# A change to a kernel

A Trainium2 kernel in Tile. Each change is traced through the code before it is run; then its result is given, and at the end why.

## The inputs

From the reference program:

~~~python
D_MODEL = 1024
BATCH = 1
SEQ = 1024
DEPTH = 1
CTX_LEN = 256
GRID_W = 64
GLA_HEADS = 4
GLA_DK = 128
GLA_DV = 256
GLA_KW = GLA_HEADS * GLA_DK
GLA_VW = GLA_HEADS * GLA_DV
GATE_RANK = 16
GATE_NORM = 16.0
CHUNK = 64
ROPE_BASE = 10000.0
POOL_WINDOWS = (2, 4, 8, 16)
POOL_GROUPS = 4
POOL_W = D_MODEL
POOL_GW = POOL_W // POOL_GROUPS
EPS = 1e-6
IN_SPLITS = (GLA_KW, GLA_KW, GLA_VW, GLA_VW, GATE_RANK, GATE_RANK, POOL_W, POOL_W, D_MODEL, D_MODEL)
D_IN = 2 * GLA_KW + 2 * GLA_VW + 2 * GATE_RANK + 2 * POOL_W + 2 * D_MODEL
kernel_name = "hybrid_gla_pool_prefix_dit"
_drawn_inputs = setup_inputs
def setup_inputs(seed: int = 0) -> dict:
    key = jax.random.key(seed)
    ks = jax.random.split(key, 24)
    f32 = jnp.float32
    nrm = lambda k, s, sc: jax.random.normal(k, s, f32) * sc
    return {
        "x": nrm(ks[0], (BATCH, SEQ, D_MODEL), 1.0),
        "c": nrm(ks[1], (BATCH, D_MODEL), 1.0),
        "ctx": nrm(ks[2], (BATCH, CTX_LEN, D_MODEL), 1.0),
        "c_ctx": nrm(ks[3], (D_MODEL,), 1.0),
        "w_mod": nrm(ks[4], (DEPTH, D_MODEL, 3 * D_MODEL), D_MODEL ** -0.5),
        "b_mod": nrm(ks[5], (DEPTH, 3 * D_MODEL), 0.01),
        "norm_g": 1.0 + nrm(ks[6], (DEPTH, D_MODEL), 0.1),
        "w_in": nrm(ks[7], (DEPTH, D_MODEL, D_IN), D_MODEL ** -0.5),
        "w_gate_up_f": nrm(ks[8], (DEPTH, GATE_RANK, GLA_KW), GATE_RANK ** -0.5),
        "b_gate_f": jax.random.uniform(ks[9], (DEPTH, GLA_KW), f32, 1.0, 5.0),
        "w_gate_up_b": nrm(ks[10], (DEPTH, GATE_RANK, GLA_KW), GATE_RANK ** -0.5),
        "b_gate_b": jax.random.uniform(ks[11], (DEPTH, GLA_KW), f32, 1.0, 5.0),
        "gla_norm_g": 1.0 + nrm(ks[12], (DEPTH, GLA_DV), 0.1),
        "w_pool": nrm(ks[13], (DEPTH, POOL_GROUPS, POOL_GW, POOL_GW), POOL_GW ** -0.5),
        "pool_scale": 1.0 + nrm(ks[14], (DEPTH, POOL_W), 0.1),
        "w_branch_a": nrm(ks[15], (DEPTH, GLA_VW, D_MODEL), GLA_VW ** -0.5),
        "w_branch_b": nrm(ks[16], (DEPTH, POOL_W, D_MODEL), POOL_W ** -0.5),
        "w_out": nrm(ks[17], (DEPTH, D_MODEL, D_MODEL), D_MODEL ** -0.5),
        "final_norm_g": 1.0 + nrm(ks[18], (D_MODEL,), 0.1),
    }
def setup_inputs(seed=0):
    import zlib
    import numpy as np
    out = dict(_drawn_inputs(seed))
    spreads = {}
    factors = {'b_mod': 4.914}
    for name, (base, spread) in spreads.items():
        noise = np.random.default_rng([zlib.crc32(name.encode()), seed]).standard_normal(out[name].shape)
        drawn = base * np.exp(spread * noise) if base else spread * noise
        out[name] = __import__('jax').numpy.asarray(drawn.astype(out[name].dtype))
    for name, factor in factors.items():
        out[name] = (out[name] * factor).astype(out[name].dtype)
    return out
~~~

## The kernel

This version passes the check below.

~~~python
from contextlib import ExitStack, nullcontext
import numpy as np
import concourse.bass as bass
import concourse.tile as tile
from concourse import mybir
from concourse._compat import with_exitstack
F32 = mybir.dt.float32
F32R = mybir.dt.float32r
U8 = mybir.dt.uint8
AF = mybir.ActivationFunctionType
ALU = mybir.AluOpType
P = 128
D = 1024
KT = D // P
L = 1024
LC = 256
NH = 4
HALF = 512
CPH = HALF // P
INV_NORM = 1.0 / 16.0
EPS = 1e-6
LEVELS = (64, 32, 16, 8, 4, 2, 1)
WINDOWS = (2, 4, 8, 16)
PAD = 8
O_Q, O_K, O_V, O_ZA, O_LR, O_UB, O_ZB, O_GA, O_GB = 0, 512, 1024, 2048, 3072, 3104, 4128, 5152, 6176
R_C, R_CC, R_BSH, R_BSC, R_NG, R_PS, R_BF, R_BB, R_GG, N_ROWS = 0, 8, 16, 24, 32, 40, 48, 52, 56, 58
C_ID, C_ONE, C_M, C_CNT, N_CONST = 0, 128, 256, 258, 284
BUFS = dict(h=32, wr=2, wh=4, wl=4, z=2, t8=1, lr=5, s2=8, sw=2, v=8, qk=8, bx=1, A=2, kt=2, S=6, S0=4, on=1,
            dec=4, r2=4)
BANKS = dict(pj=3, sc=2, o=1, st=1, tr=1)
@with_exitstack
def hybrid_kernel(ctx: ExitStack, tc: tile.TileContext, x, ctx_in, rows, w_mod, b_gate_row,
                  w_in, w_up_f, w_up_b, w_pool, w_a, w_b, w_out, fin_g, consts, masks, rope, out):
    nc = tc.nc
    sb = ctx.enter_context(tc.tile_pool(name="sb", bufs=1))
    ps = ctx.enter_context(tc.tile_pool(name="ps", bufs=1, space=bass.MemoryType.PSUM))
    dr = ctx.enter_context(tc.tile_pool(name="dr", bufs=1, space=bass.MemoryType.DRAM))
    n_tiles = [0]
    def T(tag, shape, dt=F32):
        n_tiles[0] += 1
        return sb.tile(shape, dt, name=f"{tag}_{n_tiles[0]}", tag=tag, bufs=BUFS[tag])
    def PT(tag):
        n_tiles[0] += 1
        return ps.tile([P, HALF], F32, name=f"p{tag}_{n_tiles[0]}", tag=tag, bufs=BANKS[tag])
    def const(name, shape, dt=F32):
        return sb.tile(shape, dt, name=name)
    def act(out, in_, func=AF.Copy, **kw):
        return nc.scalar.activation(out, in_, func, **kw)
    def tt(out, a, b, op):
        return nc.vector.tensor_tensor(out=out, in0=a, in1=b, op=op)
    def ts(out, a, s1, op0, s2=None, op1=None):
        if op1 is None:
            return nc.vector.tensor_scalar(out=out, in0=a, scalar1=s1, scalar2=None, op0=op0)
        return nc.vector.tensor_scalar(out=out, in0=a, scalar1=s1, scalar2=s2, op0=op0, op1=op1)
    def stt(out, a, s, b, op0, op1):
        return nc.vector.scalar_tensor_tensor(out=out, in0=a, scalar=s, in1=b, op0=op0, op1=op1)
    def mm(out, lhsT, rhs, start, stop):
        return nc.tensor.matmul(out, lhsT=lhsT, rhs=rhs, start=start, stop=stop)
    def load(out, in_):
        return nc.sync.dma_start(out=out, in_=in_)
    def split(hi, lo, src):
        act(hi, src)
        tt(lo, src, hi.bitcast(F32), ALU.subtract)
    def chunks(ap, n=P):
        return ap.rearrange("p (c n) -> p c n", n=n)
    cst = const("cst", [P, N_CONST])
    load(cst, consts)
    ident = cst[:, C_ID:C_ID + P]
    ones = cst[:, C_ONE:C_ONE + P]
    m_lo = cst[:, C_M:C_M + 1]
    m_sgn = cst[:, C_M + 1:C_M + 2]
    rows_sb = T("on", [N_ROWS, P])
    load(rows_sb, rows)
    cols = const("cols", [P, N_ROWS])
    pcol = PT("tr")
    nc.tensor.transpose(pcol[:, :N_ROWS], rows_sb, ident[:N_ROWS, :N_ROWS])
    silc = const("silc", [P, KT, 2])
    act(silc.rearrange("p k s -> p s k"), chunks(pcol[:, R_C:R_C + 16], KT), AF.Silu)
    act(cols, pcol[:, :N_ROWS])
    b1 = const("b1", [P, KT])
    ts(b1, cols[:, R_BSC:R_BSC + KT], 1.0, ALU.add)
    mhalf = const("mhalf", [P, 1])
    nc.vector.memset(mhalf, -0.5)
    msk = const("msk", [P, len(LEVELS), P], U8)
    pow_in = const("pow_in", [P, 10])
    rstd0 = const("rstd0", [P, 10])
    ssq = const("ssq", [P, 10, 2])
    junk = T("A", [P, HALF])
    xs = [None] * 10
    def load_x(t):
        tag = "S0" if t < 2 else "v" if t < 6 else "qk"
        loaded.append(t)
        src = ctx_in[t * P:(t + 1) * P] if t < 2 else x[(t - 2) * P:(t - 1) * P]
        xs[t] = [T(tag, [P, HALF]) for dh in range(2)]
        for dh in range(2):
            load(xs[t][dh], src[:, dh * HALF:(dh + 1) * HALF])
    def normalise(t):
        for dh in range(2):
            act(junk, xs[t][dh], AF.Square, accum_out=ssq[:, t, dh:dh + 1])
        tt(pow_in[:, t:t + 1], ssq[:, t, 0:1], ssq[:, t, 1:2], ALU.add)
        ts(pow_in[:, t:t + 1], pow_in[:, t:t + 1], 1.0 / D, ALU.mult, EPS, ALU.add)
        nc.gpsimd.tensor_tensor(out=rstd0[:, t:t + 1], in0=pow_in[:, t:t + 1], in1=mhalf, op=ALU.pow)
        for dh in range(2):
            ts(xs[t][dh], xs[t][dh], rstd0[:, t:t + 1], ALU.mult)
    def low_rank_weights():
        wraw = T("wr", [P, KT, 32])
        load(wraw, w_in[:, O_LR:O_LR + 32].rearrange("(k p) n -> p k n", p=P))
        wlh, wll = T("wh", [P, KT, 32], F32R), T("wl", [P, KT, 32], F32R)
        split(wlh, wll, wraw)
        wlr = T("z", [P, KT, 2, 2, 2, 16], F32R)
        for d in range(2):
            for part, srcw in enumerate((wlh, wll)):
                for rep in range(2):
                    act(wlr[:, :, d, part, rep, :], srcw[:, :, d * 16:(d + 1) * 16].bitcast(F32))
        wup = T("wr", [P, HALF])
        for rep in range(4):
            load(wup[rep * 16:(rep + 1) * 16], w_up_f)
            load(wup[64 + rep * 16:64 + (rep + 1) * 16], w_up_b)
        wup_hi, wup_lo = T("lr", [P, HALF], F32R), T("lr", [P, HALF], F32R)
        split(wup_hi, wup_lo, wup)
        return wlr, wup_hi, wup_lo
    sA = const("sA", [P, KT, 2])
    shA = const("shA", [P, KT, 2])
    pmt = PT("o")
    sil4 = const("sil4", [P, KT, 4])
    nc.gpsimd.memset(sil4, 0.0)
    act(sil4[:, :, 0:2], silc)
    cs4 = const("cs4", [P, KT, 4], F32R)
    split(cs4[:, :, 0:2], cs4[:, :, 2:4], silc)
    def modulate(kt, t0, n, c, ptag):
        pt = PT(ptag)
        for i in range(n // P):
            nc.tensor.transpose(pt[:, i * P:(i + 1) * P],
                                xs[t0 + i][kt // 4][:, (kt % 4) * P:(kt % 4 + 1) * P], ident)
        return pt[:, :n], sA[:, kt, c:c + 1], shA[:, kt, c:c + 1]
    hH = [[None] * KT for _ in range(2)]
    hL = [[None] * KT for _ in range(2)]
    def split_rows(kt, t0, n, c, hi, lo):
        pt, sc_c, sh_c = modulate(kt, t0, n, c, ("sc", "pj")[kt % 2])
        hf = T("s2", [P, n])
        if kt % 2:
            act(hf, pt, AF.Identity, scale=sc_c, bias=sh_c)
            act(hi, hf)
        else:
            act(hi, pt, AF.Identity, scale=sc_c, bias=sh_c)
            ts(hf, pt, sc_c, ALU.mult, sh_c, ALU.add)
        tt(lo, hf, hi.bitcast(F32), ALU.subtract)
    def latent_rows(g, kts):
        for kt in kts:
            hH[g][kt], hL[g][kt] = T("h", [P, HALF], F32R), T("h", [P, HALF], F32R)
            split_rows(kt, 2 + g * 4, HALF, 0, hH[g][kt], hL[g][kt])
    hcH, hcL = [None] * KT, [None] * KT
    def context_rows():
        for kt in range(KT):
            if kt % 2 == 0:
                hc2, lc2 = T("S", [P, 2, LC], F32R), T("v", [P, 2, LC], F32R)
            hcH[kt], hcL[kt] = hc2[:, kt % 2, :], lc2[:, kt % 2, :]
            split_rows(kt, 0, LC, 1, hcH[kt], hcL[kt])
    token_tiles = [2, 3, 4, 5, 0, 1, 6, 7, 8, 9]
    loaded = []
    for b in range(4):
        s_, half_ = b % 2, b // 2
        c0 = s_ * D + half_ * HALF
        pm = PT("st" if b % 2 else "tr")
        if b == 2:
            wlr, wup_hi, wup_lo = low_rank_weights()
        for kt in range(KT):
            w = T("h", [P, HALF])
            load(w, w_mod[kt * P:(kt + 1) * P, c0:c0 + HALF])
            if kt % 2 == 1 and token_tiles and b * KT + kt in (1, 3, 5, 7, 17, 19, 21, 23, 25, 27):
                load_x(token_tiles.pop(0))
                normalise(loaded[-1])
            if kt % 2 == 0:
                mm(pm[:4], sil4[:, kt, :], w, kt == 0, kt == KT - 1)
                continue
            hi, lo = T("wh", [P, HALF], F32R), T("wl", [P, HALF], F32R)
            split(hi, lo, w)
            mm(pm[:4], cs4[:, kt, :], hi, kt == 0, False)
            mm(pm[:4], cs4[:, kt, :], lo, False, kt == KT - 1)
        mrow = T("on", [4, HALF])
        act(mrow, pm[:4])
        for i in range(4):
            nc.tensor.transpose(pmt[:, b * 16 + i * 4:b * 16 + i * 4 + 4], mrow[:, i * P:(i + 1) * P], ident[:4, :4])
        mv = chunks(pmt[:, b * 16:b * 16 + 16], 4)
        ks = slice(half_ * 4, half_ * 4 + 4)
        col4 = lambda ap: chunks(ap, 1).to_broadcast([P, 4, 2])
        if s_ == 0:
            tt(shA[:, ks, :], mv[:, :, 2:4], col4(cols[:, R_BSH + half_ * 4:R_BSH + half_ * 4 + 4]), ALU.add)
            tt(shA[:, ks, :], shA[:, ks, :], mv[:, :, 0:2], ALU.add)
        else:
            tt(sA[:, ks, :], mv[:, :, 2:4], col4(b1[:, ks]), ALU.add)
            tt(sA[:, ks, :], sA[:, ks, :], mv[:, :, 0:2], ALU.add)
            tt(sA[:, ks, :], sA[:, ks, :], col4(cols[:, R_NG + half_ * 4:R_NG + half_ * 4 + 4]), ALU.mult)
        if b == 1:
            latent_rows(0, range(4))
    for t in token_tiles:
        load_x(t)
    for t in token_tiles:
        normalise(t)
    ahead = [False]
    def wslot(src, shape, col_scale=None):
        _, nk, n = shape
        per = HALF // n
        parts = []
        with tc.high_priority() if ahead[0] else nullcontext():
            raw = T("wr", shape)
            load(raw, src)
            if col_scale is not None:
                tt(raw, raw, col_scale.rearrange("p (k n) -> p k n", k=1).to_broadcast(shape), ALU.mult)
            for k0 in range(0, nk, per):
                kn = min(per, nk - k0)
                hi, lo = T("wh", [P, kn, n], F32R), T("wl", [P, kn, n], F32R)
                split(hi, lo, raw[:, k0:k0 + kn, :])
                parts += [(hi[:, i, :], lo[:, i, :]) for i in range(kn)]
        return parts
    def wcols(w, c0, n=P):
        return w[:, c0:c0 + n].rearrange("(k p) n -> p k n", p=P)
    def wquad(w, c0, col_scale=None):
        parts = []
        for kh in range(2):
            src = w[kh * HALF:(kh + 1) * HALF, c0:c0 + 256]
            parts += wslot(src.rearrange("(k p) n -> p k n", p=P), [P, 4, 256], col_scale)
        return parts
    def proj_t(w, rhs_hi, rhs_lo, n):
        pt = PT("pj")
        nk = len(w)
        for k in range(nk):
            whi, wlo = w[k]
            mm(pt[:, :n], whi, rhs_hi[k], k == 0, False)
            mm(pt[:, :n], whi, rhs_lo[k], False, False)
            mm(pt[:, :n], wlo, rhs_hi[k], False, k == nk - 1)
        return pt
    def proj_n(w, lhs_hi, lhs_lo, tok):
        pt = PT("pj")
        for k in range(KT):
            whi, wlo = w[k]
            mm(pt[:, :256], lhs_hi[k][:, tok], whi, k == 0, False)
            mm(pt[:, :256], lhs_hi[k][:, tok], wlo, False, False)
            mm(pt[:, :256], lhs_lo[k][:, tok], whi, False, k == KT - 1)
        return pt
    R = [None] * 3
    def low_rank(seg, rh, rl):
        n = LC if seg == 0 else HALF
        pt = PT("pj")
        for k in range(KT):
            wl_k = wlr[:, k].rearrange("p d a r n -> p (d a r n)")
            mm(pt[:, :n], wl_k, rh[k], k == 0, False)
            mm(pt[:, :n], wl_k, rl[k], False, k == KT - 1)
        hi_t, t_t = T("sw", [P, HALF], F32R), T("sw", [P, HALF])
        act(hi_t[:, :n], pt[:, :n])
        act(t_t[:, :n], pt[:, :n], scale=m_lo)
        R[seg] = T("lr", [P, HALF], F32R)
        stt(R[seg][:, :n], hi_t[:, :n].bitcast(F32), m_sgn, t_t[:, :n], ALU.mult, ALU.add)
    def gate_in(pt, h, d, seg, n):
        rr = R[seg][64 * d:64 * d + 64, :n]
        for i, w in enumerate((wup_hi, wup_lo)):
            mm(pt, w[64 * d:64 * d + 64, h * P:(h + 1) * P], rr, i == 0, i == 1)
        return cols[:, R_BF + 4 * d + h:R_BF + 4 * d + h + 1]
    def scan(out, src, init):
        nc.vector.tensor_tensor_scan(out=out, data0=ones[:, :out.shape[-1]], data1=src, initial=init,
                                     op0=ALU.mult, op1=ALU.add)
    S0 = [None] * NH
    def ctx_gates():
        e = [T("z", [P, 2, 2, LC]) for _ in range(2)]
        xm = T("bx", [P, 2, 2, 2, LC])
        xm = [xm[:, i] for i in range(2)]
        for h in range(NH):
            pt = PT("o")
            for d in range(2):
                pd = pt[:, d * LC:(d + 1) * LC]
                bcol = gate_in(pd, h, d, 0, LC)
                act(e[h // 2][:, h % 2, d, :], pd, AF.Abs, bias=bcol)
                ts(xm[h // 2][:, h % 2, d, :], pd, bcol, ALU.add, 0.0, ALU.min)
        for t in e:
            act(t, t, AF.Exp, scale=-1.0)
        for t in e:
            act(t, t, AF.Ln, bias=1.0)
        for h in range(NH):
            ls, eh = xm[h // 2][:, h % 2], e[h // 2][:, h % 2]
            tt(ls, ls, eh, ALU.subtract)
            for c in range(2):
                c0, c1 = c * P, (c + 1) * P
                scan(eh[:, 0, c0:c1], ls[:, 0, c0:c1], eh[:, 0, c0 - 1:c0] if c else 0.0)
            scan(eh[:, 1, 1:P], ls[:, 1, 0:P - 1], 0.0)
            scan(eh[:, 1, P:LC], ls[:, 1, P - 1:LC - 1], eh[:, 1, P - 1:P])
        for t in e:
            nc.gpsimd.memset(t[:, :, 1, 0:1], 0.0)
        return [e[h // 2][:, h % 2] for h in range(NH)]
    def transpose_k(src, tag):
        pt = PT("tr")
        for i in range(CPH):
            nc.tensor.transpose(pt[:, i * P:(i + 1) * P], src[i], ident)
        kT = T(tag, [P, CPH, P])
        act(kT, chunks(pt))
        return kT
    def ctx_k(wk):
        kc = T("s2", [P, LC])
        act(kc, proj_t(wk, hcH, hcL, LC)[:, :LC])
        return kc
    def ctx_v(wv):
        vc = T("S", [P, 2, 256])
        for t in range(2):
            act(vc[:, t, :], proj_n(wv, hcH, hcL, slice(t * P, (t + 1) * P))[:, :256])
        return vc
    def weights_k(h):
        return wslot(wcols(w_in, O_K + h * P), [P, KT, P])
    def weights_v(h):
        return wquad(w_in, O_V + h * 256)
    def ctx_state(h, kc, vc):
        bc, xc = e_ctx[h][:, 0, :], e_ctx[h][:, 1, :]
        kk = T("kt", [P, 2, LC])
        tt(kk[:, 0, :], bc[:, LC - 1:LC].to_broadcast([P, LC]), bc, ALU.subtract)
        act(kk[:, 0, :], kk[:, 0, :], AF.Exp, scale=INV_NORM)
        act(kk[:, 1, :], xc, AF.Exp, scale=INV_NORM)
        tt(kk, kk, kc.rearrange("p (d n) -> p d n", d=1).to_broadcast([P, 2, LC]), ALU.mult)
        kT = transpose_k([kk[:, d, t * P:(t + 1) * P] for d in range(2) for t in range(2)], "on")
        pt = PT("st")
        for d in range(2):
            for c in range(2):
                mm(pt[:, d * 256:(d + 1) * 256], kT[:, d * 2 + c, :], vc[:, c, :], c == 0, c == 1)
        S0[h] = T("S0", [P, 2, 256])
        act(S0[h], chunks(pt, 256))
    def rope_apply(pt, hf, scale):
        q = T("qk", [P, HALF])
        act(q, pt, scale=scale)
        sw = T("sw", [P, HALF])
        for a in range(2):
            for b in range(2):
                o = a * 64 + b * 32
                i = a * 64 + (1 - b) * 32
                load(sw[o:o + 32], q[i:i + 32])
        sl = slice(hf * HALF, (hf + 1) * HALF)
        tt(q, q, cosT[:, sl], ALU.mult)
        tt(sw, sw, sinT[:, sl], ALU.mult)
        tt(q, q, sw, ALU.add)
        return q
    def head_v(h, st):
        wv = weights_v(h)
        for t in range(8):
            if t % 2 == 0:
                vt = T("v", [P, 2, 256])
            pt = proj_n(wv, hH[t // CPH], hL[t // CPH], slice((t % CPH) * P, (t % CPH + 1) * P))
            act(vt[:, t % 2, :], pt[:, :256])
            st["v"].append(vt[:, t % 2, :])
        return wv
    def head_k(h, st):
        wk = weights_k(h)
        for hf in range(2):
            st["k"][hf] = rope_apply(proj_t(wk, hH[hf], hL[hf], HALF), hf, 1.0)
        return wk
    def head_q(h, st):
        wq = wslot(wcols(w_in, O_Q + h * P), [P, KT, P])
        for hf in range(2):
            st["q"][hf] = rope_apply(proj_t(wq, hH[hf], hL[hf], HALF), hf, float(P) ** -0.5)
    def new_head():
        return {"q": [None, None], "k": [None, None], "v": []}
    DEC_OFF = {2: 0, 4: 256, 8: 384, 16: 448, 32: 480, 64: 496, 128: 504}
    N_DEC = 508
    def outer(t, n):
        return t.rearrange("p (g f n) -> p g f n", f=4, n=n)[:, :, 0:4:3, :]
    def inner(t, n):
        return t.rearrange("p (g f n) -> p g f n", f=4, n=n)[:, :, 1:3, :]
    def level(t, hl):
        t = t.rearrange("p n d -> p (n d)").rearrange("p (g x) -> p g x", x=4 * hl)[:, :, 1:4 * hl - 1]
        return t.rearrange("p g (s r) -> p g s r", s=2)[:, :, :, 0:2 * hl - 1:2]
    def gates(h):
        both = T("bx", [P, 2, 2, HALF])
        e, one = [both[:, hf] for hf in range(2)], [None, None]
        for hf in (1, 0):
            one[hf] = [T("s2", [P, HALF]) for _ in range(2)]
            for d in range(2):
                pt = PT(('o', 'tr', 'sc', 'sc')[2 * hf + d])
                bcol = gate_in(pt, h, d, hf + 1, HALF)
                for t in range(2):
                    a = 0 if d != t else 1
                    src = chunks(pt, 2)[:, :, t:t + 1]
                    act(chunks(e[hf][:, a, :], 2)[:, :, t:t + 1], src, AF.Abs, bias=bcol)
                    ts(chunks(one[hf][a], 2)[:, :, t:t + 1], src, bcol, ALU.add, 0.0, ALU.min)
        act(both, both, AF.Exp, scale=-1.0)
        act(both, both, AF.Ln, bias=1.0)
        for hf in (1, 0):
            for a in range(2):
                tt(one[hf][a], one[hf][a], e[hf][:, a, :], ALU.subtract)
            src = one[hf]
            for hl in (2, 4, 8, 16, 32, 64, 128):
                n = HALF // hl
                dst = [e[hf][:, a, DEC_OFF[hl]:DEC_OFF[hl] + n] for a in range(2)]
                for a in range(2):
                    tt(dst[a].rearrange("p (g f n) -> p g f n", f=2, n=1), outer(src[a], 1), inner(src[1 - a], 1),
                       ALU.add)
                src = dst
        for hf in (1, 0):
            for a in range(2):
                act(one[hf][a], one[hf][a], AF.Exp, scale=INV_NORM)
        act(both[:, :, :, :N_DEC], both[:, :, :, :N_DEC], AF.Exp, scale=INV_NORM)
        return one, e
    def level_scores(hl, A, q, k):
        pl = PT("sc")
        n = P // (2 * hl)
        for c in range(CPH):
            mm(pl[:, c * P:(c + 1) * P], k[:, c * P:(c + 1) * P], level(q, hl)[:, c * n:(c + 1) * n], True, True)
        li = LEVELS.index(hl)
        nc.vector.copy_predicated(A, msk[:, li:li + 1, :].to_broadcast([P, CPH, P]), chunks(pl))
    def double_q(hl, t, dec):
        t = level(t, hl)
        dec = dec.rearrange("p (g s n) -> p g s n", s=2, n=1)[:, :, ::-1, :]
        tt(t, t, dec.to_broadcast([P, HALF // (2 * hl), 2, hl]), ALU.mult)
    def double_k(hl, cur, rest, dec):
        shape = [P, HALF // (4 * hl), 2, hl]
        new = T("s2", [P, HALF])
        (nc.vector.tensor_copy if hl < 1 else act)(inner(new, hl), inner(rest, hl))
        tt(outer(new, hl), outer(cur, hl), inner(dec, 1).to_broadcast(shape), ALU.mult)
        tt(inner(rest, hl), inner(cur, hl), outer(dec, 1).to_broadcast(shape), ALU.mult)
        return new
    def head_scores(h, st, decays):
        one, e = decays
        res = [None, None]
        for hf in (1, 0):
            q, k = st["q"][hf], st["k"][hf]
            A = T("A", [P, CPH, P])
            pd = PT("sc")
            for c in range(CPH):
                cs = slice(c * P, (c + 1) * P)
                mm(pd[:, cs], k[:, cs], q[:, cs], True, True)
            stt(A, chunks(pd), 2.0, ident.rearrange("p (c n) -> p c n", c=1).to_broadcast([P, CPH, P]),
                ALU.mult, ALU.mult)
            qd = T("z", [P, L + 2 * PAD])[:, :L].rearrange("p (n d) -> p n d", d=2)
            q2 = q.rearrange("p (g s n) -> p g s n", s=2, n=1)
            tt(level(qd, 1), q2, one[hf][0].rearrange("p (g s n) -> p g s n", s=2, n=1), ALU.mult)
            tt(qd.rearrange("p (g s) d -> p g (s d)", s=2)[:, :, 0:4:3], chunks(q, 2), chunks(one[hf][1], 2), ALU.mult)
            ck = k
            dec = one[hf]
            for hl in LEVELS[::-1]:
                level_scores(hl, A, qd, ck)
                ck = double_k(hl, ck, k, dec[0])
                double_q(hl, qd, dec[1])
                dec = [e[hf][:, a, DEC_OFF[2 * hl]:DEC_OFF[2 * hl] + HALF // (2 * hl)] for a in range(2)]
            dc = T("dec", [P, 2, CPH])
            act(dc, e[hf][:, :, DEC_OFF[P]:N_DEC])
            by_chunk = []
            for c in range(CPH):
                cs, o = slice(c * P, (c + 1) * P), c % 2
                by_chunk.append((qd[:, cs, 0], qd[:, cs, 1], (ck, k)[o][:, cs], (k, ck)[o][:, cs],
                                 dc[:, 1 - o, c:c + 1], dc[:, o, c:c + 1]))
            res[hf] = A, list(zip(*by_chunk))
        return res
    def gla(h, st, decays):
        v = st["v"]
        ST = [T("S", [P, 2, 256]) for _ in range(6)]
        slots = [t[:, i, :] for t in ST for i in range(2)]
        Sb = slots[:7] + [S0[h][:, 1, :]]
        Sf = [S0[h][:, 0, :]] + slots[7:11] + slots[:3]
        scores = head_scores(h, st, decays)
        for hf in (1, 0):
            _, (_, _, _, kb, _, db) = scores[hf]
            kT = transpose_k(kb, "kt")
            for c in range(CPH - 1, -1, -1):
                ch = hf * CPH + c
                if ch == 0:
                    continue
                if c % 2 == 1:
                    pt = chunks(PT("st"), 256)
                mm(pt[:, c % 2, :], kT[:, c, :], v[ch], True, True)
                stt(Sb[ch - 1], Sb[ch], db[c], pt[:, c % 2, :], ALU.mult, ALU.add)
        for hf in range(2):
            A, (qf, qb, kf, _, df, _) = scores[hf]
            kT = transpose_k(kf, "kt")
            for c in range(CPH):
                ch = hf * CPH + c
                if ch == 7:
                    continue
                if c % 2 == 0:
                    pt = chunks(PT("st"), 256)
                mm(pt[:, c % 2, :], kT[:, c, :], v[ch], True, True)
                stt(Sf[ch + 1], Sf[ch], df[c], pt[:, c % 2, :], ALU.mult, ALU.add)
            for cp in range(2):
                po = chunks(PT(('o', 'sc', 'tr', 'o')[2 * hf + cp]), 256)
                on = T(('sw', 'sw', 'A', 'on')[2 * hf + cp], [P, 2, 256])
                r2 = T("r2", [P, 3, 2])
                for j in range(2):
                    c = cp * 2 + j
                    ch = hf * CPH + c
                    mm(po[:, j, :], A[:, c, :], v[ch], True, False)
                    mm(po[:, j, :], qf[c], Sf[ch], False, False)
                    mm(po[:, j, :], qb[c], Sb[ch], False, True)
                    act(on[:, j, :], po[:, j, :], AF.Square, accum_out=r2[:, 0, j:j + 1])
                ts(r2[:, 1, :], r2[:, 0, :], 1.0 / 256, ALU.mult, EPS, ALU.add)
                nc.gpsimd.tensor_tensor(out=r2[:, 2, :], in0=r2[:, 1, :], in1=mhalf.to_broadcast([P, 2]), op=ALU.pow)
                for j in range(2):
                    act(on[:, j, :], po[:, j, :], scale=r2[:, 2, j:j + 1])
                c0 = hf * CPH + cp * 2
                load(o_dram[h][c0:c0 + 2].rearrange("c p n -> p c n"), on)
    msk_f = T("bx", [P, len(LEVELS), P])
    load(msk_f, masks)
    nc.vector.tensor_copy(msk, msk_f)
    rope_t = T("t8", [P, 2, L])
    load(rope_t, rope)
    cosT, sinT = rope_t[:, 0, :], rope_t[:, 1, :]
    latent_rows(0, range(4, KT))
    low_rank(1, hH[0], hL[0])
    context_rows()
    low_rank(0, hcH, hcL)
    latent_rows(1, range(0, KT))
    low_rank(2, hH[1], hL[1])
    e_ctx = ctx_gates()
    st = new_head()
    wk = head_k(0, st)
    kc = ctx_k(wk)
    head_q(0, st)
    decays = gates(0)
    wv = head_v(0, st)
    ctx_state(0, kc, ctx_v(wv))
    ahead[0] = True
    for h in range(1, NH):
        ctx_state(h, ctx_k(weights_k(h)), ctx_v(weights_v(h)))
    o_dram = [dr.tile([KT, P, 256], F32, name=f"o{h}") for h in range(NH)]
    ga_dram = [dr.tile([P, L], F32, name=f"ga{i}") for i in range(2 * NH)]
    for h in range(NH):
        gla(h, st, decays)
        if h + 1 < NH:
            st = new_head()
            decays = gates(h + 1)
            head_k(h + 1, st)
            head_q(h + 1, st)
            head_v(h + 1, st)
    def pool_gate(g):
        zb = [[None, None], [None, None]]
        for m in range(2):
            wz = wslot(wcols(w_in, O_ZB + g * 256 + m * P), [P, KT, P])
            for hf in range(2):
                zb[m][hf] = T("qk", [P, HALF])
                act(zb[m][hf], proj_t(wz, hH[hf], hL[hf], HALF), AF.Silu)
        return zb
    OPS = ("R11", "T2", "T3", "T1", "R21", "T4", "R22")
    gb_dram = [{n: dr.tile([P, HALF], F32, name=f"gb{g}_{n}") for n in OPS} for g in range(4)]
    cnt0 = [C_CNT + sum(WINDOWS[:g]) - g for g in range(4)]
    def pool_pad():
        u = T("t8", [P, 2, L + 2 * PAD])
        nc.gpsimd.memset(u[:, :, :PAD], 0.0)
        nc.gpsimd.memset(u[:, :, PAD + L:], 0.0)
        return u
    def pool_u(g):
        u = pool_pad()
        for m in range(2):
            wu = wslot(wcols(w_in, O_UB + g * 256 + m * P), [P, KT, P])
            for hf in range(2):
                act(u[:, m, PAD + hf * HALF:PAD + (hf + 1) * HALF], proj_t(wu, hH[hf], hL[hf], HALF))
        return u
    def pool_diff(g, u):
        w = WINDOWS[g]
        half = w // 2
        s = [T("z", [P, L + 2 * PAD]) for _ in range(2)]
        a, b = 1, PAD + L + 7
        tt(s[0][:, a:b], u[:, a - 1:b - 1], u[:, a:b], ALU.add)
        cur, step = 0, 1
        while step * 2 < w:
            a, b = a + step, b - step
            tt(s[1 - cur][:, a:b], s[cur][:, a - step:b - step], s[cur][:, a + step:b + step], ALU.add)
            cur, step = 1 - cur, step * 2
        sv = s[cur][:, PAD:PAD + L]
        for c0, n, t0 in ((cnt0[g], half, 0), (cnt0[g] + half, half - 1, L - half + 1)):
            if n:
                tt(sv[:, t0:t0 + n], sv[:, t0:t0 + n], cst[:, c0:c0 + n], ALU.mult)
        stt(sv, sv, 1.0 / w, u[:, PAD:PAD + L], ALU.mult, ALU.subtract)
        res = []
        for hf in range(2):
            res.append((T("s2", [P, HALF], F32R), T("s2", [P, HALF], F32R)))
            split(*res[hf], sv[:, hf * HALF:(hf + 1) * HALF])
        return res
    def block_values(g, r11, r12, r22, r21):
        dst = gb_dram[g]
        load(dst["R11"], r11)
        load(dst["R22"], r22)
        load(dst["R21"], r21)
        tt(r11, r12, r11, ALU.subtract)
        load(dst["T1"], r11)
        tt(r12, r22, r12, ALU.subtract)
        load(dst["T3"], r12)
        tt(r22, r22, r11, ALU.subtract)
        load(dst["T2"], r22)
        tt(r21, r21, r22, ALU.subtract)
        load(dst["T4"], r21)
    def pool_mix(g, d, zb):
        wp = wslot(w_pool[g].rearrange("(k p) n -> p k n", p=P), [P, 2, 256])
        for m in range(2):
            kt = 2 * g + m
            wpm = [tuple(t[:, m * P:(m + 1) * P] for t in pair) for pair in wp]
            for hf in range(2):
                pt = proj_t(wpm, [d[i][hf][0] for i in range(2)], [d[i][hf][1] for i in range(2)], HALF)
                z_ = zb[m][hf]
                stt(z_, pt, cols[:, R_PS + kt:R_PS + kt + 1], z_, ALU.mult, ALU.mult)
        block_values(g, zb[0][0], zb[0][1], zb[1][1], zb[1][0])
    half_tile = {}
    def slot2(tag, dt=F32R):
        if tag in ("t8", "bx"):
            if (tag, dt) in half_tile:
                row = half_tile.pop((tag, dt))[:, 1, :]
            else:
                half_tile[tag, dt] = T(tag, [P, 2, L + (2 * PAD if tag == "t8" else 0)], dt)
                row = half_tile[tag, dt][:, 0, :]
            return row[:, :HALF], row[:, HALF:L]
        if tag == "z":
            big = T("z", [P, L + 2 * PAD], dt)
            return big[:, :HALF], big[:, HALF:L]
        return T(tag, [P, HALF], dt), T(tag, [P, HALF], dt)
    def half(ap, hf):
        return ap[:, hf * HALF:(hf + 1) * HALF]
    def f(t):
        return t.bitcast(F32)
    def block_operands(o, val):
        def put(n, v):
            if n not in o:
                o[n] = slot2(tags[n])
                split(*o[n], v)
        r11, r12, r22, r21, tags = val
        put("R11", r11)
        tt(r11, r12, r11, ALU.subtract)
        tt(r12, r22, r12, ALU.subtract)
        put("R22", r22)
        tt(r22, r22, r11, ALU.subtract)
        put("R21", r21)
        tt(r21, r21, r22, ALU.subtract)
        for n, v in (("T2", r22), ("T3", r12), ("T1", r11), ("T4", r21)):
            put(n, v)
        return o
    def operands_h(g, tags, temps):
        k0, k1 = 2 * g, 2 * g + 1
        o = {"R11": (hH[0][k0], hL[0][k0]), "R21": (hH[0][k1], hL[0][k1]), "R22": (hH[1][k1], hL[1][k1])}
        val = [T(t, [P, HALF]) for t in temps]
        for v, (hf, kt) in zip(val, ((0, k0), (1, k0), (1, k1), (0, k1))):
            tt(v, f(hH[hf][kt]), f(hL[hf][kt]), ALU.add)
        return block_operands(o, val + [tags])
    def operands_dram(src, tags):
        o = {}
        for n in OPS:
            raw = T("qk", [P, HALF])
            load(raw, src[n])
            o[n] = slot2(tags[n])
            split(*o[n], raw)
        return o
    n_pieces = [0]
    piece_tag = ["h"]
    def block_weights(w, c0):
        raw = [T("wr", [P, 4, 256]) for _ in range(2)]
        for j in range(2):
            load(raw[j], w[:, c0:c0 + 256].rearrange("(g j p) n -> j p g n", j=2, p=P)[j])
        (l11, l21), (l12, l22) = [(r[:, :, :P], r[:, :, P:]) for r in raw]
        def piece():
            n_pieces[0] += 1
            th, tl = (("wh", "wl"), ("wh", "wl"), (piece_tag[0],) * 2)[n_pieces[0] % 3]
            return T(th, [P, 4, P], F32R), T(tl, [P, 4, P], F32R)
        res = {}
        def put(n, v):
            res[n] = piece()
            split(*res[n], v)
        put("L11", l11)
        s1 = T("on", [P, 4, P])
        tt(s1, l21, l22, ALU.add)
        tt(l21, l11, l21, ALU.subtract)
        tt(l11, s1, l11, ALU.subtract)
        put("S2", l11)
        put("S3", l21)
        put("S1", s1)
        put("L12", l12)
        tt(l12, l12, l11, ALU.subtract)
        put("L22", l22)
        put("S4", l12)
        return res
    PRODUCTS = (("L11", "R11"), ("S2", "T2"), ("S3", "T3"), ("S1", "T1"), ("L12", "R21"), ("L22", "T4"), ("S4", "R22"))
    BANK_CYCLE = ("pj", "sc", "pj", "sc", "pj")
    n_banks = [0]
    def block_product(w, c0, ops, outs, post, by_rows=False, pre=None):
        with tc.high_priority():
            wt = block_weights(w, c0)
        if pre:
            pre()
        (o11, o12), (o21, o22) = outs
        def part(pt, i, g):
            (a_hi, a_lo), (x_hi, x_lo) = wt[PRODUCTS[i][0]], ops[g][PRODUCTS[i][1]]
            mm(pt, a_hi[:, g, :], x_hi, g == 0, False)
            mm(pt, a_hi[:, g, :], x_lo, False, False)
            mm(pt, a_lo[:, g, :], x_hi, False, g == 3)
        def take(pt, i):
            if i == 0:
                act(o11, pt)
            elif i == 1:
                tt(o12, o11, pt, ALU.add)
            elif i == 2:
                tt(o21, o12, pt, ALU.add)
            elif i == 3:
                tt(o22, o21, pt, ALU.add)
                tt(o12, o12, pt, ALU.add)
                post(1, 1)
            elif i == 4:
                tt(o11, o11, pt, ALU.add)
                post(0, 0)
            elif i == 5:
                tt(o21, o21, pt, ALU.add)
                post(1, 0)
            else:
                tt(o12, o12, pt, ALU.add)
                post(0, 1)
        if by_rows:
            banks = [PT(t) for t in ("pj", "pj", "pj", "sc", "sc", "o", "st")]
            for g in range(4):
                for i in range(7):
                    part(banks[i], i, g)
            for i in range(7):
                take(banks[i], i)
            return
        for i in range(7):
            n_banks[0] += 1
            pt = PT(BANK_CYCLE[n_banks[0] % 5])
            for g in range(4):
                part(pt, i, g)
            take(pt, i)
    h_tags = {"T2": ["v"] * 4, "T3": ["lr", "lr", "S0", "S0"], "T1": ["S", "S", "S", "A"], "T4": ["bx", "bx", "kt", "sw"]}
    h_ops = []
    order = (1,0,2,3)
    def pool_gate_blocks(g, by_rows=False):
        outs = [[T("qk", [P, HALF]) for _ in range(2)] for _ in range(2)]
        block_product(w_in, O_ZB + g * 256, h_ops, outs,
                      lambda m, hf: act(outs[m][hf], outs[m][hf], AF.Silu), by_rows)
        return outs
    def pool_u_blocks(g, by_rows=False):
        u = pool_pad()
        outs = [[u[:, m, PAD + hf * HALF:PAD + (hf + 1) * HALF] for hf in range(2)] for m in range(2)]
        block_product(w_in, O_UB + g * 256, h_ops, outs, lambda m, hf: None, by_rows)
        return u
    def add_h_ops():
        k = len(h_ops)
        h_ops.append(operands_h(k, {n: t[k] for n, t in h_tags.items()},
                                ("A", "A", "sw", "sw") if k < 3 else ("wh", "wh", "wl", "wl")))
    def out_tiles(tag="s2"):
        return [[T(tag, [P, HALF]) for _ in range(2)] for _ in range(2)]
    sg_dram = [[dr.tile([P, L], F32, name=f"sg{i}_{m}") for m in range(KT)] for i in range(2)]
    def gate_pair(i, mp, tag="s2"):
        outs = out_tiles(tag)
        def post(m, hf):
            act(outs[m][hf], outs[m][hf], AF.Sigmoid)
            load(half(sg_dram[i][2 * mp + m], hf), outs[m][hf])
        block_product(w_in, (O_GB, O_GA)[i] + mp * 256, h_ops, outs, post)
    zb, d, u, h = {}, {}, {}, range(4)
    u[0] = pool_u(order[0])
    zb[0] = pool_gate(order[0])
    d[0] = [pool_diff(order[0], u[0][:, m, :]) for m in range(2)]
    u[1] = pool_u(order[1])
    for _ in range(4):
        add_h_ops()
    pool_mix(order[0], d[0], zb[0])
    d[1] = [pool_diff(order[1], u[1][:, m, :]) for m in range(2)]
    u[2] = pool_u_blocks(order[2])
    zb[1] = pool_gate_blocks(order[1])
    pool_mix(order[1], d[1], zb[1])
    zb[2] = pool_gate_blocks(order[2])
    d[2] = [pool_diff(order[2], u[2][:, m, :]) for m in range(2)]
    pool_mix(order[2], d[2], zb[2])
    u[3] = pool_u_blocks(order[3])
    zb[3] = pool_gate_blocks(order[3])
    d[3] = [pool_diff(order[3], u[3][:, m, :]) for m in range(2)]
    gate_pair(0, 0, "h")
    pool_mix(order[3], d[3], zb[3])
    piece_tag[0] = "qk"
    def release_order(tags):
        return [tags[n][g] for n in OPS for g in range(4)]
    def op_tags(lists):
        return {n: [lists[g][i] for g in range(4)] for i, n in enumerate(OPS)}
    freed = release_order(dict(h_tags, R11=["h"] * 4, R21=["h"] * 4, R22=["h"] * 4))
    b_tags = op_tags([["h"] * 4 + ["t8"] * 2 + ["z"], freed[:7], freed[7:14], freed[14:21]])
    spare = freed[21:]
    mb_dram = [dr.tile([P, L], F32, name=f"mb{m}") for m in range(KT)]
    gate = T("z", [P, L + 2 * PAD])[:, :D]
    nc.gpsimd.memset(gate, 0.0)
    load(gate[0:1, :], b_gate_row)
    def gb_operands(g):
        return operands_dram(gb_dram[g], {n: b_tags[n][g] for n in OPS})
    def gated_heads(h):
        outs, o_in = out_tiles(), {}
        def pre():
            for m, hf in ((1, 1), (0, 0), (1, 0), (0, 1)):
                o_in[m, hf] = T("qk", [P, CPH, P])
                load(o_in[m, hf], o_dram[h][hf * CPH:(hf + 1) * CPH, :, m * P:(m + 1) * P].rearrange("c p n -> p c n"))
        def post(m, hf):
            act(outs[m][hf], outs[m][hf], AF.Silu)
            pt = PT(('tr', 'o', 'st', 'sc')[2 * m + hf])
            for c in range(CPH):
                nc.tensor.transpose(pt[:, c * P:(c + 1) * P], o_in[m, hf][:, c, :], ident)
            stt(outs[m][hf], pt, cols[:, R_GG + m:R_GG + m + 1], outs[m][hf], ALU.mult, ALU.mult)
            load(half(ga_dram[2 * h + m], hf), outs[m][hf])
        block_product(w_in, O_ZA + h * 256, h_ops, outs, post, False, pre)
    gb_ops = []
    for h in range(NH):
        gated_heads(h)
    for i in range(2):
        for mp in range(4):
            if (i, mp) != (0, 0):
                gate_pair(i, mp)
            if (i, mp) == (1, 1):
                gb_ops.append(gb_operands(0))
    gb_ops += [gb_operands(g) for g in range(1, 4)]
    def pool_out(mp):
        outs, sg = out_tiles(), {}
        def pre():
            for m, hf in ((1, 1), (0, 0), (1, 0), (0, 1)):
                sg[m, hf] = T("qk", [P, HALF])
                load(sg[m, hf], half(sg_dram[0][2 * mp + m], hf))
        def post(m, hf):
            tt(outs[m][hf], outs[m][hf], sg[m, hf], ALU.mult)
            load(half(mb_dram[2 * mp + m], hf), outs[m][hf])
        block_product(w_b, mp * 256, gb_ops, outs, post, mp == 0, pre)
    for mp in range(4):
        pool_out(mp)
    freed = release_order(b_tags)
    ga_tags, rest = spare + freed[:9], freed[9:]
    mb_tags, rest = rest[:2], rest[2:]
    gaH = [[None] * KT for _ in range(2)]
    gaL = [[None] * KT for _ in range(2)]
    for kt in range(KT):
        for hf in range(2):
            pair = slot2(ga_tags[2 * kt + hf])
            raw = T("qk", [P, HALF])
            load(raw, half(ga_dram[kt], hf))
            split(*pair, raw)
            gaH[hf][kt], gaL[hf][kt] = pair
    merged = []
    for m in range(KT):
        o = [T("s2", [P, HALF]) for _ in range(2)] if m < 4 else slot2(rest.pop(0), F32)
        wy = wslot(wcols(w_a, m * P), [P, KT, P])
        mb = slot2(mb_tags[m % 2], F32)
        for hf in range(2):
            sg = T("qk", [P, HALF])
            load(sg, half(sg_dram[1][m], hf))
            load(mb[hf], half(mb_dram[m], hf))
            tt(o[hf], sg, proj_t(wy, gaH[hf], gaL[hf], HALF), ALU.mult)
            tt(o[hf], o[hf], mb[hf], ALU.add)
        merged.append(o)
        if m < 4:
            for kt in (2 * m, 2 * m + 1):
                for hf in range(2):
                    wgt = T("qk", [P, HALF])
                    load(wgt, half(w_mod[kt * P:(kt + 1) * P, 2 * D:], hf))
                    stt(half(gate, hf), wgt, silc[:, kt, 0:1], half(gate, hf), ALU.mult, ALU.add)
        elif m == 4:
            for hf in range(2):
                pt = PT("tr")
                mm(pt, ones, half(gate, hf), True, True)
                act(half(gate, hf), pt)
    mH = [[None] * KT for _ in range(2)]
    mL = [[None] * KT for _ in range(2)]
    for m in range(KT):
        for hf in range(2):
            mH[hf][m], mL[hf][m] = slot2(ga_tags[2 * m + hf])
            split(mH[hf][m], mL[hf][m], merged[m][hf])
    rest += mb_tags
    y = [slot2(rest.pop(0), F32) for t in range(KT)]
    for t in range(KT):
        for dh in range(2):
            load(y[t][dh], x[t * P:(t + 1) * P, dh * HALF:(dh + 1) * HALF])
    fg = T("z", [P, L + 2 * PAD])[:, :D]
    load(fg, fin_g.partition_broadcast(P))
    yss = const("yss", [P, KT, 4])
    yst = const("yst", [P, KT, 3])
    def finish(t, yv, fgv):
        ts(yst[:, t, 1:2], yss[:, t, 3:4], 1.0 / D, ALU.mult, yst[:, t, 0:1], ALU.add)
        nc.gpsimd.tensor_tensor(out=yst[:, t, 2:3], in0=yst[:, t, 1:2], in1=mhalf, op=ALU.pow)
        tt(yv, yv, fgv, ALU.mult)
        for dh in range(2):
            if dh:
                act(y[t][dh], y[t][dh], scale=yst[:, t, 2:3])
            else:
                ts(y[t][dh], y[t][dh], yst[:, t, 2:3], ALU.mult)
            load(out[t * P:(t + 1) * P, dh * HALF:(dh + 1) * HALF], y[t][dh])
    for c in range(4):
        cs = slice(c * 256, (c + 1) * 256)
        wo = wquad(w_out, c * 256, gate[:, cs])
        for t in range(KT):
            hf = t // CPH
            pt = proj_n(wo, mH[hf], mL[hf], slice((t % CPH) * P, (t % CPH + 1) * P))
            yv = y[t][c // 2][:, (c % 2) * 256:(c % 2 + 1) * 256]
            tt(yv, yv, pt[:, :256], ALU.add)
            sq = T("s2", [P, 256])
            act(sq, yv, AF.Square, accum_out=yss[:, t, c:c + 1])
            if c < 3:
                tt(yv, yv, fg[:, cs], ALU.mult)
            if c == 2:
                nc.vector.tensor_reduce(out=yst[:, t, 0:1], in_=yss[:, t, :3], op=ALU.add, axis=mybir.AxisListType.X)
                ts(yst[:, t, 0:1], yst[:, t, 0:1], 1.0 / D, ALU.mult, EPS, ALU.add)
            if c == 3:
                finish(t, yv, fg[:, cs])
def shape_constants():
    cst = np.zeros((P, N_CONST), np.float32)
    cst[:, C_ID:C_ID + P] = np.eye(P)
    cst[:, C_ONE:C_ONE + P] = 1.0
    lo_row = (np.arange(P) // 16) % 2
    cst[:, C_M] = lo_row
    cst[:, C_M + 1] = 1 - 2 * lo_row
    c0 = C_CNT
    for w in WINDOWS:
        h = w // 2
        cst[:, c0:c0 + h] = w / (np.arange(h) + h)
        t = np.arange(L - h + 1, L)
        cst[:, c0 + h:c0 + w - 1] = w / (L - t + h)
        c0 += w - 1
    i = np.arange(P)
    masks = np.zeros((P, len(LEVELS), P), np.float32)
    for n, h in enumerate(LEVELS):
        same = (i[:, None] // (2 * h)) == (i[None, :] // (2 * h))
        other = (i[:, None] // h) != (i[None, :] // h)
        masks[:, n, :] = same & other
    nf = 32
    freqs = (np.float32(10000.0) ** (-np.arange(nf, dtype=np.float32) / nf)).astype(np.float32)
    t = np.arange(L)
    row, col = (t // 64).astype(np.float32), (t % 64).astype(np.float32)
    rope = np.zeros((P, 2, L), np.float32)
    for a, pos in enumerate((row, col)):
        ang = (pos[None, :] * freqs[:, None]).astype(np.float32)
        for b in range(2):
            sl = slice(a * 64 + b * 32, a * 64 + b * 32 + 32)
            rope[sl, 0] = np.cos(ang)
            rope[sl, 1] = np.sin(ang) * (1 if b else -1)
    return cst, masks, rope
def kernel(**inputs):
    import concourse.bacc as bacc
    from concourse.bass_utils import run_bass_kernel_spmd
    def get(name):
        return np.ascontiguousarray(inputs[name])
    b_mod = get("b_mod")[0]
    rows = np.concatenate([
        get("c").reshape(8, P), get("c_ctx").reshape(8, P), b_mod[:2 * D].reshape(16, P),
        get("norm_g").reshape(8, P), get("pool_scale").reshape(8, P), get("b_gate_f").reshape(4, P),
        get("b_gate_b").reshape(4, P), get("gla_norm_g").reshape(2, P)], axis=0)
    cst, masks, rope = shape_constants()
    arrays = {
        "x": get("x")[0], "ctx": get("ctx")[0], "rows": rows, "w_mod": get("w_mod")[0],
        "b_gate_row": np.ascontiguousarray(b_mod[2 * D:]).reshape(1, D), "w_in": get("w_in")[0],
        "w_up_f": get("w_gate_up_f")[0], "w_up_b": get("w_gate_up_b")[0], "w_pool": get("w_pool")[0],
        "w_a": get("w_branch_a")[0], "w_b": get("w_branch_b")[0], "w_out": get("w_out")[0],
        "fin_g": get("final_norm_g"), "consts": cst, "masks": masks, "rope": rope,
    }
    nc = bacc.Bacc("TRN2", target_bir_lowering=False, num_devices=1)
    args = [nc.dram_tensor(n, a.shape, mybir.dt.from_np(a.dtype), kind="ExternalInput").ap()
            for n, a in arrays.items()]
    args.append(nc.dram_tensor("out", (L, D), F32, kind="ExternalOutput").ap())
    with tile.TileContext(nc) as tc:
        hybrid_kernel(tc, *args)
    r = run_bass_kernel_spmd(nc, [arrays], core_ids=[0])
    return r.results[0]["out"].reshape(1, L, D)
~~~

## The check

Each version is built for the chip and then run in the instruction-level simulator with its race detector on. The run must end, and the outputs must be finite and agree with the reference within bounds. A version can fail by a data race, a semaphore race, a deadlock, NaN or inf, wrong values, a read of memory that it has not written, or a refusal by the build. The simulator fills memory that was never written with NaN and refuses most reads of bytes that still belong to an earlier tile. Tile gives a tile its slot at its first write; tiles of one tag take their slots in the order in which the code first writes them, while other ready work may be reordered; a deadlock over slots is found when the kernel is built.

## Change 1, to the kernel above

~~~diff
--- before.py
+++ after.py
@@ -396,11 +396,18 @@
         return one, e
     def level_scores(hl, A, q, k):
         pl = PT("sc")
-        n = P // (2 * hl)
+        n, hc = P // (2 * hl), P // 2
         for c in range(CPH):
-            mm(pl[:, c * P:(c + 1) * P], k[:, c * P:(c + 1) * P], level(q, hl)[:, c * n:(c + 1) * n], True, True)
+            for r in range(2):
+                cols_, k0 = (c * P + (1 - r if hl == hc else r) * hc), c * P + r * hc
+                ql = level(q, hl)
+                ql = ql[:, c:c + 1, 1 - r, :] if hl == hc else ql[:, c * n + r * n // 2:c * n + (r + 1) * n // 2]
+                mm(pl[r * hc:(r + 1) * hc, cols_:cols_ + hc], k[:, k0:k0 + hc], ql, True, True)
         li = LEVELS.index(hl)
-        nc.vector.copy_predicated(A, msk[:, li:li + 1, :].to_broadcast([P, CPH, P]), chunks(pl))
+        for r in range(2):
+            rs, o = slice(r * hc, (r + 1) * hc), (1 - r if hl == hc else r) * hc
+            nc.vector.copy_predicated(A[rs, :, o:o + hc], msk[rs, li:li + 1, o:o + hc].to_broadcast([hc, CPH, hc]),
+                                      chunks(pl)[rs, :, o:o + hc])
     def double_q(hl, t, dec):
         t = level(t, hl)
         dec = dec.rearrange("p (g s n) -> p g s n", s=2, n=1)[:, :, ::-1, :]
~~~

### Trace

1. The diff has one hunk, in `level_scores`, with two parts.
- Matmul part: one 128×128 matmul per chunk becomes two 64×64 matmuls (`r` = 0, 1). It touches PSUM tag "sc" (2 banks, tile `pl`), the partition range `r*hc:(r+1)*hc`, the column start `cols_`, the lhsT columns `k0:k0+hc`, and a slice of `level(q, hl)`. New names: `hc` = 64, `cols_`, `k0`, `ql`.
- Copy part: one `copy_predicated` becomes two, each on partitions `rs` and columns `o:o+hc` of `A` (tag "A"), `msk` and `chunks(pl)`.

2. Shape of `level(q, hl)`. `qd` is [P, 512, 2], flattened to 1024 columns. Groups of `x=4*hl` give 256/hl groups. The slice `1:4*hl-1` has length 4hl-2 and splits into s=2, r=2hl-1. The step `0:2*hl-1:2` keeps hl elements. The view is [P, 256/hl, 2, hl]. Side s=0 takes flat offsets 1, 3, ..., 2hl-1, which are tokens 0..hl-1 with d=1. Side s=1 takes offsets 2hl, ..., 4hl-2, which are tokens hl..2hl-1 with d=0. One group is 2hl tokens in order, and `n = P // (2*hl)` groups make a chunk of 128 tokens.

3. Are the slices for hl < 64 the right tokens? The loop runs hl = 1, 2, 4, 8, 16, 32, 64.
- hl=1: n=64. With c=0, r=0 the groups are 0:32, tokens 0..63; r=1 gives 32:64, tokens 64..127.
- Python reads `r * n // 2` as (r·n)//2. For hl=32, n=2: r=0 gives c·2 : c·2+1, and r=1 gives c·2+1 : c·2+2. One group of 64 tokens each.
- hl=8: n=8, c=2, r=1 gives groups 20:24, which is 4×16 = 64 tokens, 320..383. `cols_` = 256+64 = 320 and `k0` = 320. These agree.
- Last trip, hl=32, c=3, r=1: group 7:8 of 8, tokens 448..511, `cols_` = 448, ending at 512. In bounds.
Each matmul yields keys r·64.. against queries r·64.., the diagonal block of the old product.

4. Is the slice for hl = 64 right? n=1 and the view is [P, 4, 2, 64]. `ql[:, c:c + 1, 1 - r, :]` has shape [P, 1, 64].
- c=0, r=0: side 1, tokens 64..127 with d=0; `cols_` = 64, `k0` = 0. Keys 0..63 against queries 64..127.
- c=0, r=1: side 0, tokens 0..63 with d=1; `cols_` = 0, `k0` = 64.
- c=3, r=0: `cols_` = 448, `k0` = 384; r=1: `cols_` = 384, `k0` = 448.
The old matmul put side 0 in columns 0..63 and side 1 in columns 64..127 of the chunk, so the new blocks land where the old off-diagonal blocks did, with the same values.

5. Does the mask ever select a block that is no longer computed? The mask is `same & other`, with `same` comparing `i // (2*h)`. For h ≤ 32, 2h ≤ 64 divides 64, so `same` implies both indices lie in the same half: only diagonal 64-blocks. For h = 64, `same` is always true and `other` requires different halves: only off-diagonal blocks. These are the blocks of steps 3 and 4. Nothing selected is dropped, and `LEVELS.index(hl)` is unchanged.

6. Does the copy read PSUM that was not written? Half of `pl` is now left unwritten per level. The copy for `r` reads `chunks(pl)[rs, :, o:o + hc]` with `o = (1 - r if hl == hc else r) * hc`, the same offset as in `cols_`. For chunk c the columns are c·128+o to c·128+o+64 on partitions r·64 to r·64+64, written by the matmul (c, r). For hl=64, r=0 that is partitions 0..63, columns 64..127, 192..255, 320..383, 448..511, all four written. The read set equals the write set; no stale bytes of an earlier "sc" tile are touched.

7. Who writes `A` and `msk` first? `stt(A, chunks(pd), 2.0, ident..., ALU.mult, ALU.mult)` writes all of `A` before the level loop, so the elements the predicate leaves alone are defined. `nc.vector.tensor_copy(msk, msk_f)` writes all of `msk` at the start. Both are covered.

8. Written-bits. Every matmul has start and stop `True, True`. The Trainium skill, "PSUM — Partial Sum Buffer", states that a first matmul clears bits over the bank on the quadrants it writes, not data, and overwrites its own output. r=0 touches quadrants 0–1 and r=1 quadrants 2–3. Later chunks clear earlier chunks' bits while their data remains, and nothing accumulates afterwards into `pl`. Later users of the "sc" banks (`pd`, `gate_in`, `po`, `part`) each open with start true over all 128 partitions.

9. Is the new matmul legal? lhsT `k[:, k0:k0+hc]` and `ql` both start at SBUF partition 0 with K=128, M=64, N=64, fp32. The output starts at PSUM partition 0 or 64. The Trainium skill, "TensorE: Matmul & The Clock Gate", states that the column tile position is the start partition of the output, at 0, 32, 64 or 96; 64 is among them. The rhs has at most three free dims, as before, with one fewer at hl=64. The output lies within one bank.

10. Bank conflict between neighbours on TensorE? The two matmuls of one chunk are different column tiles of the same row tile, writing disjoint partitions of one bank. The PSUM page quotes that different column tiles may access one bank at once, and warns only of different row tiles; here both read rows from partition 0. Against VectorE, the copies read `pl` and the matmuls write the same tile, so Tile tracks the dependency and serialises two engines on one bank. All eight matmuls are traced before both copies. Reuse of the slot waits for the release after both copies.

11. The copies on VectorE. For r=1, `A[rs]`, `msk[rs]` and `chunks(pl)[rs]` all start at partition 64 with 64 partitions. The Trainium skill, "VectorE: DVE Perf Modes", states that the compiler refuses `CopyPredicated` when SBUF inputs start at different partitions, and that a hang needs two SBUF inputs in different quadrants; here all start together. Only one input is in PSUM. The shapes are [64, 4, 64] on all three; the broadcast expands the size-1 level dim to CPH with hc partitions. The neighbours are the other copy, on disjoint partitions of `A`, and `double_k` and `double_q`, which rewrite `k` and `qd` after the matmuls have read them, a dependency Tile draws from the same tiles as before.

12. Slots and waits. There is still one `PT("sc")` per call and no new SBUF tile, so allocation order and space are unchanged. No explicit semaphore is added or removed.

13. Weighing. Indices, mask coverage, written regions and accumulation flags agree with the old computation, and each kept element is the same 128-term dot product. The riskiest new access is the matmul into `pl[64:128, cols_:cols_ + hc]` and its read-back; it is closed by the matching offset `o = (1 - r if hl == hc else r) * hc` in the copy and by partition 64 being a legal column position. The version should pass.

Verdict before the run: it passes the check (chance of passing: 85 in 100).

### Result

The version passed the check. It also gave the right result on a Trainium2 chip.

## Why change 1 passed

A near version read memory that it had not written, or went out of bounds:

~~~text
RuntimeError: Attempt to read data for psum tensor psc_360_1800 (id: 75) accessed memory that's potentially conflicting with
  - psc_241_1019 (line 44, id: 44)
~~~

From that version to this one:

~~~diff
--- before.py
+++ after.py
@@ -405,5 +405,8 @@
                 mm(pl[r * hc:(r + 1) * hc, cols_:cols_ + hc], k[:, k0:k0 + hc], ql, True, True)
         li = LEVELS.index(hl)
-        nc.vector.copy_predicated(A, msk[:, li:li + 1, :].to_broadcast([P, CPH, P]), chunks(pl))
+        for r in range(2):
+            rs, o = slice(r * hc, (r + 1) * hc), (1 - r if hl == hc else r) * hc
+            nc.vector.copy_predicated(A[rs, :, o:o + hc], msk[rs, li:li + 1, o:o + hc].to_broadcast([hc, CPH, hc]),
+                                      chunks(pl)[rs, :, o:o + hc])
     def double_q(hl, t, dec):
         t = level(t, hl)
~~~

After the change each call of `level_scores` writes only half of `pl`: eight 64×64 blocks of a 128×512 tile, at partitions `r * hc:(r + 1) * hc` and columns from `cols_`. The other half still holds an earlier "sc" tile's bytes.

The copy loop keeps the read inside the written half: `o = (1 - r if hl == hc else r) * hc` is the offset used in `cols_`, so `chunks(pl)[rs, :, o:o + hc]` covers exactly those blocks. The mask `same & other` selects only diagonal blocks for hl ≤ 32 and only off-diagonal blocks for 64, so nothing is lost.

The near version kept the single copy over `chunks(pl)`. Its message shows `psc_360_1800`, conflicting with `psc_241_1019`. Counting `n_tiles` through the code, tile 360 is the first `pl` (hl=1 of hf=1), which that copy reads, and tile 241 is an "sc" tile of `gates(0)`. The deciding rule comes from the check and the message: the simulator refuses most reads of bytes that still belong to an earlier tile, here even where the mask discards them. That copy also stands in the original kernel, where four 128×128 matmuls filled all of `pl`.

The Trainium skill, "PSUM — Partial Sum Buffer", differs from the message: unwritten bytes keep old data and stay readable. The near version on a chip is not run.

The trace in hindsight. Step 6 decided it: the read set equals the write set, the risk the near version's message shows. Step 5 closed the values.

Step 11 holds for `k` only at hl=1 in "rewrite `k` and `qd` after the matmuls have read them": `double_k` rewrites `k`, which is the lhsT only at hl=1; at the other six levels the matmuls read `ck`, a fresh "s2" tile. The finding is unaffected.

Step 8's list omits the "sc" transposes in `gated_heads` and the later `pl` tiles, whose matmuls open with start true on 64 partitions each, not 128. Step 10 rested on Tile's ordering, which no printed line shows. The pass and the chip run settle that ordering for these runs and the legality of an output at partition 64 (step 9).

To carry over. When matmuls are narrowed to write only some blocks of a PSUM tile, check that every reader of that tile, a `copy_predicated` included, is narrowed to the same partitions and column offsets. A mask that discards the unwritten elements does not keep the simulator from refusing the read.
